# A change to a kernel

A Trainium2 kernel in raw Bass. Each change is traced through the code before it is run; then its result is given, and at the end why.

## The inputs

From the reference program:

~~~python
D_MODEL = 1024
BATCH = 1
SEQ = 128
DEPTH = 2
DEC_BATCH = 1
DEC_SEQ = 512
PAST_LEN = 128
GRID_W = 64
HEAD_DIM = 64
N_HEADS = 8
N_KV_HEADS = 2
ATTN_WIDTH = N_HEADS * HEAD_DIM
KV_WIDTH = N_KV_HEADS * HEAD_DIM
POOL_WIDTH = D_MODEL - ATTN_WIDTH
POOL_WINDOWS = (2, 4, 8, 16)
N_POOL_GROUPS = 4
POOL_GROUP_DIM = POOL_WIDTH // N_POOL_GROUPS
IN_WIDTH = ATTN_WIDTH + 2 * KV_WIDTH + POOL_WIDTH
D_FF = 2816
CONV_WIDTH = 3
Q_BLOCK = 128
ROPE_THETA = 10000.0
EPS = 1e-6
N_MOD = 6
kernel_name = 'hybrid_attn_pool_diffusion_trunk'
_drawn_inputs = setup_inputs
def setup_inputs(seed: int = 0) -> dict:
    key = jax.random.key(seed)
    ks = jax.random.split(key, 24)
    nrm = jax.random.normal
    f32 = jnp.float32
    d = D_MODEL
    return {
        'x_prompt': nrm(ks[0], (BATCH, SEQ, d), f32),
        'x_sample': nrm(ks[1], (DEC_BATCH, DEC_SEQ, d), f32),
        'cache_k': nrm(ks[2], (DEC_BATCH, DEPTH, PAST_LEN, N_KV_HEADS, HEAD_DIM), f32),
        'cache_v': nrm(ks[3], (DEC_BATCH, DEPTH, PAST_LEN, N_KV_HEADS, HEAD_DIM), f32),
        'c': nrm(ks[4], (DEC_BATCH, d), f32),
        'c_ctx': nrm(ks[5], (d,), f32),
        'w_mod': nrm(ks[6], (DEPTH, d, N_MOD * d), f32) * (0.5 * d ** -0.5),
        'b_mod': nrm(ks[7], (DEPTH, N_MOD * d), f32) * 0.01,
        'norm1_g': 1.0 + 0.05 * nrm(ks[8], (DEPTH, d), f32),
        'w_in': nrm(ks[9], (DEPTH, d, IN_WIDTH), f32) * d ** -0.5,
        'q_norm_g': 1.0 + 0.05 * nrm(ks[10], (DEPTH, HEAD_DIM), f32),
        'k_norm_g': 1.0 + 0.05 * nrm(ks[11], (DEPTH, HEAD_DIM), f32),
        'w_pool': nrm(ks[12], (DEPTH, N_POOL_GROUPS, POOL_GROUP_DIM, POOL_GROUP_DIM), f32) * POOL_GROUP_DIM ** -0.5,
        'pool_scale': 1.0 + 0.05 * nrm(ks[13], (DEPTH, POOL_WIDTH), f32),
        'w_out': nrm(ks[14], (DEPTH, d, d), f32) * d ** -0.5,
        'norm2_g': 1.0 + 0.05 * nrm(ks[15], (DEPTH, d), f32),
        'w_up': nrm(ks[16], (DEPTH, d, 2 * D_FF), f32) * d ** -0.5,
        'conv_w': nrm(ks[17], (DEPTH, CONV_WIDTH, 2 * D_FF), f32) * CONV_WIDTH ** -0.5,
        'conv_b': nrm(ks[18], (DEPTH, 2 * D_FF), f32) * 0.01,
        'w_down': nrm(ks[19], (DEPTH, D_FF, d), f32) * D_FF ** -0.5,
        'final_norm_g': 1.0 + 0.05 * nrm(ks[20], (d,), f32),
    }
def setup_inputs(seed=0):
    import zlib
    import numpy as np
    out = dict(_drawn_inputs(seed))
    spreads = {}
    factors = {'cache_k': 8.0,
     'cache_v': 6.665,
     'b_mod': 3.696,
     'q_norm_g': 8.0,
     'pool_scale': 3.926,
     'conv_b': 8.0}
    for name, (base, spread) in spreads.items():
        noise = np.random.default_rng([zlib.crc32(name.encode()), seed]).standard_normal(out[name].shape)
        drawn = base * np.exp(spread * noise) if base else spread * noise
        out[name] = __import__('jax').numpy.asarray(drawn.astype(out[name].dtype))
    for name, factor in factors.items():
        out[name] = (out[name] * factor).astype(out[name].dtype)
    return out
~~~

## The kernel

This version passes the check below. Parts that the changes do not touch are left out, as marked.

~~~python
from contextlib import ExitStack
import numpy as np
import concourse.bass as bass
from concourse import mybir
F32 = mybir.dt.float32
F32R = mybir.dt.float32r
ALU = mybir.AluOpType
ACT = mybir.ActivationFunctionType
AX_X = mybir.AxisListType.X
P = 128
HALF = P // 2
QUAD = 32
# ... lines 13 to 19 left out
def shape_constants(n_prompt, n_sample, head_dim):
    ident = np.eye(P, dtype=np.float32)
# ... lines 22 to 37 left out
    fold = np.tile(np.eye(QUAD), (P // QUAD, P // QUAD))
# ... lines 39 to 41 left out
def build(nc, x_prompt, x_sample, cache_k, cache_v, c, c_ctx, w_mod, b_mod, norm1_g, w_in,
          q_norm_g, k_norm_g, w_pool, pool_scale, w_out, norm2_g, w_up, conv_w, conv_b,
          w_down, final_norm_g, consts, y_prompt, y_sample, new_k, new_v):
    DEPTH, D, IN_WIDTH = w_in.shape
    TP, TS = x_prompt.shape[1], x_sample.shape[1]
    T = TP + TS
# ... lines 48 to 55 left out
    NK = D // P
    NT = T // P
# ... lines 58 to 61 left out
    N_MOD = 6
    SCALE = float(HD) ** -0.5
    assert TP == P and TS % P == 0 and KV == P and PAST == P and NF % NG == 0
    SEG = ((0, 0, TP), (1, TP, T))
# ... lines 66 to 77 left out
    def tile_in(L):
        return L * PER_LAYER
# ... lines 80 to 88 left out
        at = 0 if b == 1 else NH // 2
# ... lines 90 to 96 left out
    GROUP_END = {end: i for i, (end, _, _) in enumerate(GROUPS)}
    with ExitStack() as ctx:
        def sb(name, shape, dt=F32, at=ctx):
            return at.enter_context(nc.sbuf_tensor(name, shape, dt))
        def sem(name):
            return ctx.enter_context(nc.semaphore(name))
# ... lines 103 to 107 left out
        mod_acc = sb("mod_acc", [P, 2, D])
        mod_part = sb("mod_part", [P, 2, D // QUAD])
        n_const = consts.shape[1]
        cst = sb("cst", [P, n_const])
        ident, head_ones, ones = (cst[:, i * P:(i + 1) * P] for i in range(3))
        cos, sin = (cst[:, 3 * P + i * TS:3 * P + (i + 1) * TS] for i in range(2))
        fold = cst[:, n_const - P:n_const]
        edge = cst[:, 3 * P + 2 * TS:n_const - P].rearrange("p (g s e c) -> p g s e c", g=NPOOL, s=2, e=2)
        vec = sb("vec", [P, DEPTH, 3, P])
        mod = sb("mod", [P, DEPTH, N_MOD, 2, NK])
        gain = sb("gain", [P, DEPTH, 2, 2, NK])
# ... lines 119 to 122 left out
        val = sb("val", [P, NT, P])
        k_out = sb("k_out", [P, P])
        sq = sb("sq", [P, 2, T])
        ssum = sb("ssum", [P, T])
        v_feat = sb("v_feat", [P, T])
        prob = [sq[:, 0, :], sq[:, 1, :], v_feat[:, :]]
        small = sb("small", [P, 3, 4])
# ... lines 130 to 136 stand in the diff
        XE_SCALAR, XE_VECTOR = [4, 6], [0, 1, 2, 3, 5, 7]
        with ExitStack() as inputs:
            in_hi = sb("in_hi", [P, NK, T], F32R, at=inputs)
            in_lo = sb("in_lo", [P, NK, T], F32R, at=inputs)
            with ExitStack() as own:
                xin = sb("xin", [P, NT, D], at=own)
# ... lines 143 to 149 stand in the diff
            with ExitStack() as own:
                qk = sb("qk", [P, 3, T], at=own)
                k_rstd = sb("k_rstd", [P, T], at=own)
                keys = sb("keys", [P, T + PAST], at=own)
                q_st = sb("q_st", [P, NH, T], F32R, at=own)
                k_hi = sb("k_hi", [P, KV // HD, T + PAST], F32R, at=own)
                k_lo = sb("k_lo", [P, KV // HD, T + PAST], F32R, at=own)
                rope = sb("rope", [P, 2, TS], at=own)
                prob_t = sb("prob_t", [P, 2, T], at=own)
# ... lines 159 to 161 left out
                U_W = U_S + TS + PAD
# ... lines 163 to 175 left out
        pair = [ctx.enter_context(nc.psum_tensor(f"pair{i}", [P, 2 * 512], F32)) for i in range(4)]
        LIN0 = 512 - EDGE
        lin = [pair[i][:, LIN0:LIN0 + T] for i in range(4)]
        MODP = 832
        V_BMOD, V_CONVB, V_N1, V_N2, V_PS, V_QG, V_KG = (0, 0), (0, 48), (0, 92), (0, 100), (0, 108), (0, 112), (0, 113)
        V_TAP = ((1, 0), (1, NF * 2), (2, 0))
        V_FIN = (2, 44)
        N_ROWS = (114, 88, 52)
        assert 2 * NF == 44 and NK == 8
        def v(L, place, i, n=1):
            return vec[:, L, place[0], ds(place[1] + i, n)]
        s_const, s_rows, s_x = sem("const_loaded"), sem("rows_loaded"), [sem(f"x_loaded{b}") for b in range(5)]
        s_crow = sem("cond_rows_loaded")
        s_vec_t, s_vec = sem("vec_transposed"), sem("vec_ready")
# ... lines 190 to 196 stand in the diff
        s_lin, s_free = sem("lin_done"), sem("lin_free")
        s_gain, s_mfirst = sem("gain_ready"), sem("first_used")
        s_xsq = sem("x_squares_summed")
        s_mraw = [sem(f"mod_loaded{i}") for i in range(2)]
        s_macc, s_mred, s_mod = sem("mod_accumulated"), sem("mod_reduced"), sem("mod_ready")
        s_mpart = sem("mod_part_summed")
        s_sld, s_second = [sem(f"second_loaded{i}") for i in range(2)], sem("second_used")
        s_srow, s_st = sem("second_rows_copied"), sem("second_transposed")
        s_xupd, s_sq, s_ss, s_ss0 = sem("x_updated"), sem("squares_ready"), sem("squares_summed"), sem("sum_cleared")
        s_stat, s_sd, s_rstd, s_bc = sem("stat_done"), sem("std_ready"), sem("rstd_ready"), sem("rstd_spread")
        s_nt, s_hhi, s_h = sem("normed"), sem("h_hi_ready"), sem("h_ready")
# ... lines 208 to 222 left out
        s_first, s_const0 = [sem(f"first_loaded{i}") for i in range(8)], sem("ident_loaded")
# ... lines 224 to 239 left out
        def o_place(G):
            _, b, pairs = GROUPS[G]
            at = ((G // 2 + (1 if b == 0 else 0)) % 2) * 512
            src = pair[3][:, at:at + len(pairs) * P].rearrange("p (t c) -> p t c", t=len(pairs))
# ... lines 244 to 275 left out
        def _(sp):
            def load_w(n, s, src, nk):
                if not isinstance(n, int) or n >= 2:
                    sp.wait_ge(s_wlo, n - 1)
                sp.dma_start(w_raw[:, s, 0:nk, :], src).then_inc(s_raw[s], 16)
            def load_mod(C, k, s):
                if C is None:
                    return
                if not isinstance(k, int) or unit(C, k) >= 2:
                    sp.wait_ge(s_macc, 2 * k + (2 * unit(C, 0) - 2))
                L, ch = C // N_MOD, C % N_MOD
                sp.dma_start(mod_raw[:, s, :], w_mod[L, ds(k * P, P), ch * D:(ch + 1) * D]).then_inc(s_mraw[s], 16)
# ... lines 288 to 299 stand in the diff
            def load_in(L, n):
                load_w(tile_in(L) + n, n % 2, w_in_v[L][:, :, IN_COLUMN[n]:IN_COLUMN[n] + P], NK)
            def load_out(L, m):
                load_w(tile_out(L) + m, m % 2, w_out_v[L][:, :, m * P:(m + 1) * P], NK)
# ... lines 304 to 319 stand in the diff
                if L > 0:
                    sp.wait_ge(s_o, L * NU)
                sp.dma_start(past[:, 0, :], cache_k[0, L].rearrange("t h d -> t (h d)")).then_inc(s_past, 16)
                sp.dma_start(past[:, 1, :], cache_v[0, L].rearrange("t h d -> t (h d)")).then_inc(s_past, 16)
                sp.dma_start(wp[:, :, :], w_pool[L].rearrange("g c d -> c g d")).then_inc(s_wp, 16)
                for n in range(N_IN):
                    if n + 4 < N_IN:
# ... lines 327 to 334 stand in the diff
                        load_mod(4, s, s)
                def load_up(j, L=L, g=0):
                    for s in range(2):
                        load_w(tile_up(L, g) + 2 * j + s, s,
                               w_up_v[L][:, :, ds(s * FF + (g * FG + j) * P, P)], NK)
# ... lines 340 to 352 left out
                for g in range(NG):
                    A, B, C = mlp_chunks(L, g)
# ... lines 355 to 385 left out
            for i, b in enumerate(Y_VECTOR):
                sp.wait_ge(s_yn, i + 1)
                dst = y_prompt[0] if b == 0 else y_sample[0, (b - 1) * P:b * P, :]
                sp.dma_start(dst, yout[:, b, :]).then_inc(s_out, 16)
            sp.wait_ge(s_out, 16 * (NT + 2 * DEPTH))
        @block.gpsimd
        def _(pool):
# ... lines 393 to 418 left out
            for L in range(DEPTH):
# ... lines 420 to 432 left out
                for g in range(NPOOL):
                    pool.wait_ge(s_u, 2 * (L * NPOOL + g + 1))
                    src, lo, hi = u[:, g, :], 0, U_W
                    for r in range(g + 1):
                        left, right = (1, 0) if r == 0 else (2 ** (r - 1), 2 ** (r - 1))
                        lo, hi = lo + left, hi - right
# ... lines 439 to 446 left out
                        src = dst
# ... lines 448 to 484 left out
        def _(act_e):
            def hi(n, s, nk):
                act_e.wait_ge(s_raw[s], 16 * slot_loads(n, s))
                if not isinstance(n, int) or n >= 2:
                    act_e.wait_ge(s_lin, n - 1)
                act_e.activation(w_hi[:, s, 0:nk, :], w_raw[:, s, 0:nk, :], ACT.Copy).then_inc(s_whi, 1)
# ... lines 491 to 519 left out
            def std_b(i):
                act_e.wait_ge(s_stat, i)
                act_e.activation(rtok[:, 0:A_TILES[0]], pair[3][:, 0:A_TILES[0]], ACT.Sqrt, bias=eps[:, 0:1],
                                 scale=1.0 / D).then_inc(s_sd, 1)
            def norm(i, L, which, n, upd, early, after):
# ... lines 525 to 531 left out
                act_e.wait_ge(s_mod, L * N_MOD + 3 * which + 1)
                for k in range(NK):
                    for ci, a, b in SEG_A:
                        act_e.wait_ge(s_nta, (i - 1) * NK + k + 1)
                        act_e.activation(in_hi[:, k, a:b], norm_t[:, k % 2, a:b], ACT.Identity,
                                         bias=mod[:, L, 3 * which, ci, k:k + 1]).then_inc(s_hhia, 1)
# ... lines 538 to 547 left out
                for k in range(NK):
                    for ci, a, b in SEG_B:
                        act_e.wait_ge(s_nt, 2 * (i * NK + k) + 1 + ci)
                        act_e.activation(in_hi[:, k, a:b], norm_t[:, k % 2, a:b], ACT.Identity,
                                         bias=mod[:, L, 3 * which, ci, k:k + 1]).then_inc(s_hhi, 1)
                if early:
                    act_e.wait_ge(s_raw[1], 16 * slot_loads(n + 5, 1))
                    act_e.wait_ge(s_lin, n + 2)
                    act_e.activation(w_hi[:, 1, 0:NK, :], w_raw[:, 1, 0:NK, :], ACT.Copy).then_inc(s_whi, 1)
            for src, at, n, t in ((b_mod, 0, 48, 0), (conv_b, 48, 44, 0), (norm1_g, 92, NK, 0), (norm2_g, 100, NK, 0),
                                  (pool_scale, 108, NPOOL, 0)):
                act_e.dma_start(rows[at:at + n, :, t, :], src.rearrange("l (r c) -> r l c", c=P)).then_inc(s_rows, 16)
# ... lines 560 to 564 left out
            for src, at in ((q_norm_g, 112), (k_norm_g, 113)):
                for i in range(2):
                    act_e.dma_start(rows[at:at + 1, :, 0, i * HD:(i + 1) * HD],
                                    src.rearrange("l (r c) -> r l c", r=1)).then_inc(s_rows, 16)
            for tap, (t, at) in enumerate(V_TAP):
                act_e.dma_start(rows[at:at + 2 * NF, :, t, :],
                                conv_w[:, tap, :].rearrange("l (r c) -> r l c", c=P)).then_inc(s_rows, 16)
            for L in range(DEPTH):
                act_e.dma_start(rows[44:44 + NK, L, 2, :], final_norm_g.rearrange("(r c) -> r c", c=P)).then_inc(s_rows, 16)
            for b in range(NT):
                act_e.wait_ge(s_x[b], 16)
                if b >= 2:
                    act_e.wait_ge(s_xsq, b - 1)
                act_e.activation(mod_raw[:, b % 2, :], xin[:, b, :],
# ... lines 579 to 605 stand in the diff
                def k_std():
                    act_e.wait_ge(s_qst, L * NE + 1)
                    act_e.activation(k_rstd[:, :], lin[2], ACT.Sqrt, bias=eps[:, 0:1], scale=1.0 / HD).then_inc(s_qsd, 1)
                def q_std():
                    act_e.wait_ge(s_qst, (L + 1) * NE)
                    act_e.activation(rq[:, 0, :], pair[3][:, 0:NQ * NT * 2], ACT.Sqrt, bias=eps[:, 1:2],
                                     scale=1.0 / (HD * SCALE ** 2)).then_inc(s_qsd, 1)
                def q_hi(e, heads=(0, 1)):
                    act_e.wait_ge(s_qk, L * NE + e + 1)
                    for i in heads:
                        a = i * HALF
                        act_e.activation(q_st[a:a + HALF, 2 * (e - 1) + i, :], qk[a:a + HALF, e % 3, :],
# ... lines 618 to 624 stand in the diff
                    e = e_of(n)
                    if e is not None:
                        E = L * NE + e
                        if e >= 2:
                            act_e.wait_ge(s_qst, E - 1)
                        elif L > 0:
                            act_e.wait_ge(s_stat, 2 * L)
                        act_e.activation(sq[:, E % 2, :], lin[n % 2], ACT.Square).then_inc(s_qsq, 1)
# ... lines 633 to 636 left out
                        if e == 0:
                            act_e.activation(qk[:, 0, :], lin[n % 2], ACT.Copy).then_inc(s_free, 1)
                        else:
                            act_e.activation(qk[:, e % 3, :], lin[n % 2], ACT.Copy, scale=v(L, V_QG, 0)).then_inc(s_free, 1)
                    elif n == IN_V:
                        act_e.activation(v_feat[:, :], lin[n % 2], ACT.Copy).then_inc(s_free, 1)
# ... lines 643 to 646 left out
                    if n == IN_Q + 1:
# ... lines 648 to 651 left out
                        act_e.activation(val[:, :, :], pair[2][:, 0:T].rearrange("p (t c) -> p t c", t=NT),
                                         ACT.Copy).then_inc(s_val, 1)
                        act_e.activation(keys[:, TP:TP + PAST], pair[2][:, T:T + P], ACT.Copy).then_inc(s_pk, 1)
# ... lines 655 to 658 left out
                        for g in range(KV // HD):
                            for a in (g * HALF, (1 - g) * HALF):
                                act_e.activation(k_hi[a:a + HALF, g, :], keys[g * HALF:(g + 1) * HALF, :],
                                                 ACT.Copy).then_inc(s_ks_hi, 1)
                    if n == IN_Q + 2:
                        act_e.wait_ge(s_kt, L + 1)
                        act_e.activation(k_out[:, :], pair[2][:, T:T + P], ACT.Copy).then_inc(s_kout, 1)
# ... lines 666 to 677 left out
                for i in range(NU + 4):
                    if i < NU:
# ... lines 680 to 684 left out
                        act_e.activation(prob[i % 3][:, 0:nkeys], lin[i % 2][:, 0:nkeys], ACT.Exp,
                                         bias=small[:, i % 3, 0:1], scale=rq_of(0, i),
# ... lines 687 to 698 left out
                    if i - 4 in GROUP_END:
                        src, dst = o_place(GROUP_END[i - 4])
# ... lines 701 to 781 left out
            act_e.wait_ge(s_rstd, i + 1)
# ... lines 783 to 786 left out
        def _(dve):
            def y_copy(m):
                dve.wait_ge(s_yt, m + 1)
                dve.tensor_copy(yout[:, :, m * P:(m + 1) * P],
                                y_place(m).rearrange("p (t c) -> p t c", t=NT)).then_inc(s_ye, 1)
            def o_low(L, G):
                src, dst = o_place(G)
                dve.wait_ge(s_ohi, L * NO + G + 1)
                dve.tensor_tensor(in_lo[dst], src, in_hi[dst].bitcast(F32), ALU.subtract).then_inc(s_olo, 1)
            def lo(n, s, nk):
                dve.wait_ge(s_whi, n + 1)
                if isinstance(n, int) and n in OWN:
                    hi_, lo_ = own_place(n)
                    dve.tensor_tensor(lo_, w_raw[:, s, 0:nk, :], hi_.bitcast(F32), ALU.subtract).then_inc(s_wlo, 1)
                    return
                dve.tensor_tensor(w_lo[:, s, 0:nk, :], w_raw[:, s, 0:nk, :], w_hi[:, s, 0:nk, :].bitcast(F32),
                                  ALU.subtract).then_inc(s_wlo, 1)
# ... lines 804 to 808 left out
            def mod_unit_at(C, k, s, half, first, conds=(0, 1)):
# ... lines 810 to 814 left out
                for ci in conds:
                    if first:
                        dve.tensor_scalar(mod_acc[:, ci, :], mod_raw[:, s, :], cond[:, ci, 0:1], None,
                                          ALU.mult).then_inc(s_macc, 1)
                    else:
                        dve.wait_ge(s_macc, 2 * k + (2 * unit(C, 0) + ci - 1))
                        dve.scalar_tensor_tensor(out=mod_acc[:, ci, :], in0=mod_raw[:, s, :],
                                                 scalar=cond[:, ci, ds(k, 1)], in1=mod_acc[:, ci, :],
                                                 op0=ALU.mult, op1=ALU.add).then_inc(s_macc, 1)
            def mod_part_sums(C):
# ... lines 825 to 829 left out
                dve.tensor_reduce(mod_part[:, :, :].rearrange("p i b -> p (i b)"),
                                  mod_acc[:, :, :].rearrange("p i (b r) -> p (i b) r", r=QUAD), AX_X, ALU.add,
                                  apply_transpose=True).then_inc(s_mpart, 1)
            def mod_finish(C):
                if C is None:
# ... lines 835 to 842 stand in the diff
                        ins = dve.tensor_tensor(mod[:, L, ch, ci, :].rearrange("p (j t) -> p j t", j=2), sums,
                                                v(L, V_BMOD, ch * NK, NK).rearrange("p (j t) -> p j t", j=2), ALU.add)
                else:
                    dve.wait_ge(s_mred, C - 3)
                    for r in range(P // QUAD):
                        rows_ = slice(r * QUAD, (r + 1) * QUAD)
                        sums = pair[2][rows_, MODP:MODP + 2 * D // QUAD].rearrange("p (i k r) -> p i k r", i=2, r=P // QUAD)
                        bias = vec[rows_, L, V_BMOD[0], V_BMOD[1] + ch * NK:V_BMOD[1] + (ch + 1) * NK]
                        ins = dve.tensor_tensor(mod[rows_, L, ch, :, :], sums[:, :, :, r],
                                                bias.rearrange("p (o k) -> p o k", o=1).to_broadcast([QUAD, 2, NK]), ALU.add)
                ins.then_inc(s_mod, 1)
                if ch % 3 == 1:
                    dve.wait_ge(s_mod, C + 1)
                    for ci in range(2):
                        ins = dve.scalar_tensor_tensor(out=gain[:, L, ch // 3, ci, :], in0=mod[:, L, ch, ci, :],
                                                       scalar=1.0, in1=v(L, (V_N1, V_N2)[ch // 3], 0, NK),
                                                       op0=ALU.add, op1=ALU.mult)
                    ins.then_inc(s_gain, 1)
            def norm(i, L, which, n, res, C, early, after):
                def scaled(k, half):
                    for ci, a, b in SEG_A if half == 0 else SEG_B:
                        if k >= 2:
                            if half == 0:
                                dve.wait_ge(s_ha, (i - 1) * NK + k - 1)
                            else:
                                dve.wait_ge(s_h, 2 * (i * NK + k - 2) + 1 + ci)
                        dve.scalar_tensor_tensor(out=norm_t[:, k % 2, a:b], in0=x[:, k, a:b],
                                                 scalar=gain[:, L, which, ci, k:k + 1], in1=lin[3][:, a:b],
                                                 op0=ALU.mult, op1=ALU.mult).then_inc(s_nta if half == 0 else s_nt, 1)
                def low(k, half):
                    for ci, a, b in SEG_A if half == 0 else SEG_B:
                        if half == 0:
                            dve.wait_ge(s_hhia, (i - 1) * NK + k + 1)
                        else:
                            dve.wait_ge(s_hhi, 2 * (i * NK + k) + 1 + ci)
                        dve.scalar_tensor_tensor(out=in_lo[:, k, a:b], in0=norm_t[:, k % 2, a:b],
                                                 scalar=mod[:, L, 3 * which, ci, k:k + 1],
                                                 in1=in_hi[:, k, a:b].bitcast(F32),
                                                 op0=ALU.add, op1=ALU.subtract).then_inc(s_ha if half == 0 else s_h, 1)
# ... lines 882 to 890 left out
                dve.wait_ge(s_gain, 2 * L + which + 1)
# ... lines 892 to 905 left out
                dve.wait_ge(s_bc, i + 1)
# ... lines 907 to 914 left out
            def recip_a(i):
                dve.wait_ge(s_sda, i)
                dve.reciprocal(rtok[:, A_TILES[0]:NT], rtok[:, A_TILES[0]:NT]).then_inc(s_rstda, 1)
            def recip_b(i):
                dve.wait_ge(s_sd, i + 1)
                dve.reciprocal(rtok[:, 0:A_TILES[0]], rtok[:, 0:A_TILES[0]]).then_inc(s_rstd, 1)
# ... lines 921 to 927 left out
            def residual_b(N, s, L, ch, m):
                dve.wait_ge(s_lin, N + 1)
                for ci, a, b in SEG_B:
                    ins = dve.scalar_tensor_tensor(out=x[:, m, a:b], in0=lin[s][:, a:b],
                                                   scalar=mod[:, L, ch, ci, m:m + 1], in1=x[:, m, a:b],
                                                   op0=ALU.mult, op1=ALU.add)
                ins.then_inc(s_xupd, 1)
            def residual(N, s, L, ch, m):
                dve.wait_ge(s_lin, N + 1)
                for ci, a, b in SEG:
                    ins = dve.scalar_tensor_tensor(out=x[:, m, a:b], in0=lin[s][:, a:b],
                                                   scalar=mod[:, L, ch, ci, m:m + 1], in1=x[:, m, a:b],
                                                   op0=ALU.mult, op1=ALU.add)
# ... lines 941 to 949 stand in the diff
                    dve.wait_ge(s_xe, XE_SCALAR.index(k) + 1)
                else:
# ... lines 952 to 975 stand in the diff
                    dve.reciprocal(k_rstd[:, :], k_rstd[:, :]).then_inc(s_qrs, 1)
                    dve.wait_ge(s_qrs, 2 * L + 1)
                    dve.wait_ge(s_free, L * (N_IN - NPOOL) + 1)
                    for d, a, b in ((keys[:, 0:TP], 0, TP), (keys[:, TP + PAST:], TP, T)):
                        ins = dve.scalar_tensor_tensor(out=d, in0=qk[:, 0, a:b], scalar=v(L, V_KG, 0),
                                                       in1=k_rstd[:, a:b], op0=ALU.mult, op1=ALU.mult)
                    ins.then_inc(s_kn, 1)
                    dve.wait_ge(s_kn, L + 1)
                def q_recip():
                    dve.wait_ge(s_qsd, 2 * L + 2)
                    dve.reciprocal(rq[:, 0, :], rq[:, 0, :]).then_inc(s_qrs, 1)
                    dve.wait_ge(s_qrs, 2 * L + 2)
                    dve.tensor_scalar(rq[:, 1, :], rq[:, 0, :], -1.0, None, ALU.mult).then_inc(s_nrq, 1)
# ... lines 989 to 996 left out
                def q_low(e, heads=(0, 1)):
                    for i in heads:
                        a, o = i * HALF, (1 - i) * HALF
                        dve.wait_ge(s_qs_hi, 2 * (L * NQ + e - 1) + i + 1)
                        dve.tensor_tensor(q_st[o:o + HALF, 2 * (e - 1) + i, :], qk[a:a + HALF, e % 3, :],
                                          q_st[a:a + HALF, 2 * (e - 1) + i, :].bitcast(F32),
                                          ALU.subtract).then_inc(s_qs, 1)
# ... lines 1004 to 1010 left out
                def pool_low(g):
                    dve.wait_ge(s_phi, L * NPOOL + g + 1)
                    dve.scalar_tensor_tensor(out=in_lo[:, NQ + g, :], in0=lin[g % 2], scalar=v(L, V_PS, g),
                                             in1=in_hi[:, NQ + g, :].bitcast(F32), op0=ALU.mult,
                                             op1=ALU.subtract).then_inc(s_plo, 1)
                for n in range(N_IN):
                    N = tile_in(L) + n
                    dve.wait_ge(s_lin, N + 1)
                    if n < NPOOL:
                        if n == 0:
                            dve.wait_ge(s_upad, 3 * (L + 1))
                        src = lin[2 if n == 2 else n % 2]
                        dve.tensor_copy(u[:, n, U_P:U_P + TP], src[:, 0:TP]).then_inc(s_u, 1)
                        dve.tensor_copy(u[:, n, U_S:U_S + TS], src[:, TP:T]).then_inc(s_u, 1)
# ... lines 1025 to 1032 left out
                    if n == IN_Q + 1:
                        for g in range(KV // HD):
                            for i, a in enumerate((g * HALF, (1 - g) * HALF)):
                                dve.wait_ge(s_ks_hi, (L * 2 + g) * 2 + 1)
                                own = slice(g * HALF, (g + 1) * HALF)
# ... lines 1038 to 1090 left out
                for g in range(NG):
                    base = tile_up(L, g)
                    A, B, C = mlp_chunks(L, g)
# ... lines 1094 to 1145 left out
            def scaled(b):
                dve.tensor_scalar(yout[:, b, 0:n_copied(b) * P], yout[:, b, 0:n_copied(b) * P], rtok[:, b:b + 1], None, ALU.mult)
                dve.tensor_scalar(yout[:, b, n_copied(b) * P:D], y_rest(b), rtok[:, b:b + 1], None, ALU.mult).then_inc(s_yn, 1)
# ... lines 1149 to 1163 left out
            dve.wait_ge(s_rstd, i + 1)
# ... lines 1165 to 1169 left out
        def _(pe):
# ... lines 1171 to 1177 left out
            def linear(n, s, nk, rhs_hi, rhs_lo, dst=None, wait_k=None, order=None):
                pe.wait_ge(s_wlo, n + 1)
                order = list(order or range(nk))
                for k in order:
                    if wait_k is not None:
                        wait_k(k)
                    ins = split_matmul(lin[s] if dst is None else dst, s, k, rhs_hi, rhs_lo, k, k == order[0], k == order[-1])
                ins.then_inc(s_lin, 1)
            def product(dst, w, rhs, start, stop, halves=HALVES):
# ... lines 1187 to 1195 stand in the diff
                        product(lin[s], w_lo[:, s, k, :], rhs_hi[:, k, :], False, False)
                    wait_lo(k)
                    for s in range(2):
                        ins = product(lin[s], w_hi[:, s, k, :], rhs_lo[:, k, :], False, k == nk - 1)
                        if k == nk - 1:
                            ins.then_inc(s_lin, 1)
            def linear_third(n, nk, rhs_hi, rhs_lo, dst):
                w, w_low = own_place(n)
                pe.wait_ge(s_whi, n + 1)
                for k in range(nk):
                    product(dst, w[:, k, :], rhs_hi[:, k, :], k == 0, False)
                    product(dst, w[:, k, :], rhs_lo[:, k, :], False, False)
                pe.wait_ge(s_wlo, n + 1)
                for k in range(nk):
                    ins = product(dst, w_low[:, k, :], rhs_hi[:, k, :], False, k == nk - 1)
                ins.then_inc(s_lin, 1)
# ... lines 1212 to 1306 left out
            def spread_tiles(tiles):
                for b in tiles:
                    ins = pe.matmul(lin[3][:, b * P:(b + 1) * P], rtok[:, b:b + 1].to_broadcast([P, P]), ident,
                                    start=True, stop=True)
                return ins
            def spread_half(i, half):
                if half == 0:
                    pe.wait_ge(s_rstda, i)
                    spread_tiles(A_TILES).then_inc(s_bca, 1)
                else:
                    pe.wait_ge(s_rstd, i + 1)
                    spread_tiles(B_TILES).then_inc(s_bc, 1)
            def mod_reduce(C):
# ... lines 1320 to 1322 left out
                pe.wait_ge(s_mod, C)
                pe.matmul(pair[2][:, MODP:MODP + 2 * D // QUAD], fold, mod_part[:, :, :].rearrange("p i b -> p (i b)"),
                          start=True, stop=True).then_inc(s_mred, 1)
            def keep_busy(n, dst=pair[2][:, 0:P]):
                for _ in range(n):
                    pe.matmul(dst, ident, ident, start=True, stop=True)
# ... lines 1329 to 1342 left out
            def y_transpose_b(m):
# ... lines 1344 to 1348 left out
                for b in B_TILES:
                    dst = pair[2][:, b * P:(b + 1) * P] if m == NK - 2 else y_rest(b)
                    ins = pe.transpose(dst, yf[:, m % 2, b * P:(b + 1) * P], ident)
                ins.then_inc(s_yt7, 1)
            y_hooks = {(0, 0): lambda: y_transpose(NK - 3), (0, 6): y_transpose_a, (1, 5): lambda: y_transpose_b(NK - 2)}
# ... lines 1354 to 1372 stand in the diff
            pe.wait_ge(s_cond, 1)
            def x_emptied(k):
                if k in XE_SCALAR:
                    pe.wait_ge(s_xe, XE_SCALAR.index(k) + 1)
                else:
                    pe.wait_ge(s_xe_dve, XE_VECTOR.index(k) + 1)
            for k in range(NK):
                if k >= 2:
                    x_emptied(k - 2)
# ... lines 1382 to 1415 stand in the diff
                    ins = product(lin[2], head_ones, sq[:, E % 2, :], True, True)
                else:
                    if E % NE == 1:
                        pe.wait_ge(s_qsd, 2 * (E // NE) + 1)
                    for b in range(NT):
                        c = ((E % NE - 1) * NT + b) * 2
                        ins = pe.matmul(pair[3][:, c:c + 2], sq[:, E % 2, b * P:(b + 1) * P], head_ones[:, 0:P:HD],
                                        start=True, stop=True)
# ... lines 1424 to 1434 stand in the diff
                for n in range(3, N_IN):
                    if n - 2 < IN_K:
                        pe.wait_ge(s_u, 2 * (L * NPOOL + n - 1))
                    else:
                        pe.wait_ge(s_free, L * (N_IN - NPOOL) + n - 1 - IN_K)
# ... lines 1440 to 1450 stand in the diff
                        ins.then_inc(s_st, 1)
                    if n == IN_Q:
                        pe.wait_ge(s_qsd, 2 * L + 1)
                        pe.wait_ge(s_free, L * (N_IN - NPOOL) + IN_V - IN_K + 1)
                        pe.wait_ge(s_past, 32 * (L + 1))
                        for b in range(NT):
                            pe.transpose(pair[2][:, b * P:(b + 1) * P], v_feat[:, b * P:(b + 1) * P], ident)
                        pe.transpose(pair[2][:, T:T + P], past[:, 0, :], ident).then_inc(s_vt, 1)
                    if n == IN_Q + 2:
                        pe.wait_ge(s_pk, L + 1)
                        pe.wait_ge(s_kn, L + 1)
                        pe.transpose(pair[2][:, T:T + P], keys[:, 0:P], ident).then_inc(s_kt, 1)
# ... lines 1463 to 1559 left out
                for g in range(NG):
                    base = tile_up(L, g)
                    A, B, C = mlp_chunks(L, g)
# ... lines 1563 to 1623 left out
~~~

## The check

Each version is built for the chip and then run in the instruction-level simulator with its race detector on. The run must end, and the outputs must be finite and agree with the reference within bounds. A version can fail by a data race, a semaphore race, a deadlock, NaN or inf, wrong values, a read of memory that it has not written, or a refusal by the build. The simulator fills memory that was never written with NaN and refuses most reads of bytes that still belong to an earlier tile. The race detector takes semaphore waits and drains, with what follows from them, as order. Queue order serves between TensorE's matmuls and transposes, except in the row-tile case below; on another engine it does not order a compute instruction's write after an earlier compute instruction's read, whatever the distance. It also counts as data races, when nothing orders them, two engines on one PSUM bank and 32-partition quadrant, reads included; two matmuls from different row tiles of one tiling mode into one bank and quadrant; and two Pool instructions in which different Q7 cores both read or both write the same 16 partitions, the cores being counted from each operand's start partition. A wait on an engine's compute instruction covers its earlier compute instructions. Most reads of SBUF or PSUM bytes last written under another tensor's name are refused, padding included.

## Change 1, to the kernel above

~~~diff
--- before.py
+++ after.py
@@ -130,7 +130,8 @@
         rtok = sb("rtok", [P, NT])
         rq = sb("rq", [P, 2, NQ * NT * 2])
         cond_cols = ssum[:, 0:NK * QUAD].rearrange("p (k r) -> p k r", k=NK)
-        first_rows = mod_acc[:, 1, 0:512]
+        first_rows = mod_acc[:, 1, 0:512].rearrange("p (s c) -> p s c", s=2)
+        first_gain = sb("first_gain", [P, NK])
         second_place = [t[:, :, :].rearrange("p s d -> p (s d)") for t in (mod_raw, mod_acc)]
         second_rows = mod_acc[:, 0, 0:512]
         Y_SCALAR, Y_VECTOR = [4, 1], [3, 0, 2]
@@ -143,7 +144,7 @@
                 rows = sb("rows", [P, DEPTH, 3, P], at=own)
                 cond_rows = sb("cond_rows", [2 * NK, P], at=own)
                 N_FIRST = 6
-                w_first = sb("w_first", [P, N_FIRST, 2 * D], at=own)
+                w_first = sb("w_first", [P, N_FIRST, 2, NK, P], at=own)
                 xhat = xin[:, :, :].rearrange("p b d -> p (b d)").rearrange("p (k t) -> p k t", k=NK)
             with ExitStack() as own:
                 norm_t = sb("norm_t", [P, 2, T], at=own)
@@ -190,7 +191,8 @@
         s_cond, s_eps = sem("cond_ready"), sem("eps_ready")
         s_xt, s_xe, s_xe_dve = sem("x_transposed"), sem("x_evacuated"), sem("x_evacuated_by_vector")
         s_c32, s_c32z = sem("cond_columns_ready"), sem("cond_columns_cleared")
-        s_frow, s_ft = sem("first_rows_copied"), sem("first_transposed")
+        s_frow, s_fcol, s_fmod = sem("first_rows_copied"), sem("first_columns_done"), sem("first_feature_ready")
+        s_fgain, s_ht = sem("first_gain_ready"), sem("h_ready_for_parts")
         s_xhat = sem("x_scaled")
         s_raw = [sem(f"w_loaded{i}") for i in range(2)]
         s_whi, s_wlo = sem("w_hi_ready"), sem("w_lo_ready")
@@ -288,12 +290,14 @@
             def load_first(k):
                 if k >= N_FIRST:
                     sp.wait_ge(s_mfirst, k - N_FIRST + 1)
-                sp.dma_start(w_first[:, k % N_FIRST, :], w_mod[0, k * P:(k + 1) * P, 0:2 * D]).then_inc(s_first[k], 16)
+                for ch in range(2):
+                    src = w_mod[0][:, ch * D + k * P:ch * D + (k + 1) * P].rearrange("(i p) n -> p i n", p=P)
+                    sp.dma_start(w_first[:, k % N_FIRST, ch, :, :], src).then_inc(s_first[k], 16)
             def load_second(k):
                 if k == 0:
                     sp.wait_ge(s_xsq, NT)
                 elif k == 1:
-                    sp.wait_ge(s_ft, 1)
+                    sp.wait_ge(s_fcol, NK)
                 else:
                     sp.wait_ge(s_second, k - 1)
                 sp.dma_start(second_place[k % 2], w_mod[0, k * P:(k + 1) * P, 2 * D:4 * D]).then_inc(s_sld[k % 2], 16)
@@ -304,16 +308,17 @@
             for i, src in enumerate((c_ctx, c.rearrange("a d -> (a d)"))):
                 sp.dma_start(cond_rows[i * NK:(i + 1) * NK, :], src.rearrange("(r c) -> r c", c=P)).then_inc(s_crow, 16)
             sp.dma_start(ident, consts[:, 0:P]).then_inc(s_const0, 16)
+            sp.dma_start(fold, consts[:, n_const - P:n_const]).then_inc(s_const0, 16)
             for b in range(NT):
                 src = x_prompt[0] if b == 0 else x_sample[0, (b - 1) * P:b * P, :]
                 sp.dma_start(xin[:, b, :], src).then_inc(s_x[b], 16)
             for k in range(NK):
                 load_first(k)
-                if k >= NK - 2:
-                    load_in(0, k - (NK - 2))
+                if 1 <= k <= 2:
+                    load_in(0, k - 1)
             for n in range(2, 4):
                 load_in(0, n)
-            sp.dma_start(cst[:, P:n_const], consts[:, P:n_const]).then_inc(s_const, 16)
+            sp.dma_start(cst[:, P:n_const - P], consts[:, P:n_const - P]).then_inc(s_const, 16)
             load_second(0)
             load_second(1)
             for L in range(DEPTH):
@@ -327,8 +332,8 @@
                         load_in(L, n + 4)
                     else:
                         load_out(L, n + 4 - N_IN)
-                    if L == 0 and 1 <= n < NK - 1:
-                        load_second(n + 1)
+                    if L == 0 and 2 <= n < NK:
+                        load_second(n)
                 if L == 0:
                     sp.wait_ge(s_second, NK)
                     for s in range(2):
@@ -579,27 +584,32 @@
                                  ACT.Square, accum_out=rtok[:, b:b + 1]).then_inc(s_xsq, 1)
             for k in XE_SCALAR:
                 act_e.wait_ge(s_xt, k + 1)
-                act_e.activation(x[:, k, :], pair[2 + k % 2][:, 0:T], ACT.Copy).then_inc(s_xe, 1)
+                act_e.activation(x[:, k, :], pair[k % 2][:, 0:T], ACT.Copy).then_inc(s_xe, 1)
             act_e.wait_ge(s_eps, 2)
             act_e.wait_ge(s_xsq, NT)
             act_e.activation(rtok[:, :], rtok[:, :], ACT.Sqrt, bias=eps[:, 0:1], scale=1.0 / D).then_inc(s_sd, 1)
             for L in range(DEPTH):
                 act_e.wait_ge(s_vec_t, L + 2)
                 for t in range(3):
-                    ins = act_e.activation(vec[:, L, t, 0:N_ROWS[t]], pair[2][:, t * P:t * P + N_ROWS[t]], ACT.Copy)
+                    ins = act_e.activation(vec[:, L, t, 0:N_ROWS[t]], pair[L][:, t * P:t * P + N_ROWS[t]], ACT.Copy)
                 ins.then_inc(s_vec, 1)
-            hi(0, 0, NK)
-            act_e.wait_ge(s_mfirst, NK)
-            act_e.activation(first_rows, pair[0][:, 0:512], ACT.Copy).then_inc(s_frow, 1)
-            hi(1, 1, NK)
-            act_e.wait_ge(s_gain, 1)
-            act_e.wait_ge(s_mod, 2)
+            for n in range(2):
+                hi(n, n, NK)
             for k in range(NK):
+                act_e.wait_ge(s_mfirst, k + 1)
+                if k >= 2:
+                    act_e.wait_ge(s_fcol, k - 1)
+                act_e.activation(first_rows[:, k % 2, :], pair[2][:, k % 2 * 512:k % 2 * 512 + 2 * P], ACT.Copy).then_inc(s_frow, 1)
+                act_e.wait_ge(*((s_fmod, k + 1) if k < NK - 1 else (s_gain, 1)))
                 act_e.wait_ge(s_xhat, k + 1)
+                if k >= 2:
+                    act_e.wait_ge(s_h, 2 * (k - 1))
                 for ci, a, b in SEG:
-                    act_e.activation(in_hi[:, k, a:b], xhat[:, k, a:b], ACT.Identity,
+                    act_e.activation(sq[:, k % 2, a:b], xhat[:, k, a:b], ACT.Identity,
                                      scale=gain[:, 0, 0, ci, k:k + 1],
-                                     bias=mod[:, 0, 0, ci, k:k + 1]).then_inc(s_hhi, 1)
+                                     bias=mod[:, 0, 0, ci, k:k + 1]).then_inc(s_ht, 1)
+                act_e.wait_ge(s_ht, 2 * (k + 1))
+                act_e.activation(in_hi[:, k, :], sq[:, k % 2, :], ACT.Copy).then_inc(s_hhi, 2)
             for L in range(DEPTH):
                 if L == 0:
                     hi_own(tile_in(L) + 2)
@@ -618,7 +628,7 @@
                                          ACT.Copy).then_inc(s_qs_hi, 1)
                 for n in range(N_IN):
                     N = tile_in(L) + n
-                    if L == 0 and n == NK:
+                    if L == 0 and n == NK + 1:
                         act_e.wait_ge(s_second, NK)
                         act_e.activation(second_rows, pair[3][:, 512:1024], ACT.Copy).then_inc(s_srow, 1)
                     act_e.wait_ge(s_lin, N + 1)
@@ -835,8 +845,8 @@
                     return
                 L, ch = C // N_MOD, C % N_MOD
                 if C < 4:
-                    dve.wait_ge(s_ft if C < 2 else s_st, 1)
-                    bank = pair[1][:, 0:512] if C < 2 else pair[3][:, 512:1024]
+                    dve.wait_ge(s_st, 1)
+                    bank = pair[3][:, 512:1024]
                     for ci in range(2):
                         at = 2 * (C % 2)
                         sums = bank.rearrange("p (t j r) -> p j t r", t=4, j=4)[:, at:at + 2, :, ci]
@@ -941,9 +951,10 @@
                 ins.then_inc(s_xupd, 1)
             for k in XE_VECTOR:
                 dve.wait_ge(s_xt, k + 1)
-                dve.tensor_copy(x[:, k, :], pair[2 + k % 2][:, 0:T]).then_inc(s_xe_dve, 1)
-            dve.wait_ge(s_sd, 1)
-            dve.reciprocal(rtok[:, :], rtok[:, :]).then_inc(s_rstd, 1)
+                dve.tensor_copy(x[:, k, :], pair[k % 2][:, 0:T]).then_inc(s_xe_dve, 1)
+                if k == XE_VECTOR[-2]:
+                    dve.wait_ge(s_sd, 1)
+                    dve.reciprocal(rtok[:, :], rtok[:, :]).then_inc(s_rstd, 1)
             dve.wait_ge(s_bc, 1)
             for k in range(NK):
                 if k in XE_SCALAR:
@@ -952,24 +963,21 @@
                     dve.wait_ge(s_xe_dve, XE_VECTOR.index(k) + 1)
                 dve.tensor_tensor(xhat[:, k, :], x[:, k, :], lin[3], ALU.mult).then_inc(s_xhat, 1)
             dve.wait_ge(s_vec, 1)
-            lo(0, 0, NK)
-            for C in range(2):
-                mod_finish(C)
-            lo(1, 1, NK)
-            dve.wait_ge(s_gain, 1)
-            dve.wait_ge(s_mod, 2)
+            dve.scalar_tensor_tensor(out=first_gain[:, :], in0=v(0, V_BMOD, NK, NK), scalar=1.0, in1=v(0, V_N1, 0, NK),
+                                     op0=ALU.add, op1=ALU.mult).then_inc(s_fgain, 1)
+            dve.wait_ge(s_fgain, 1)
             for k in range(NK):
-                dve.wait_ge(s_xhat, k + 1)
-                if k >= 2:
-                    dve.wait_ge(s_h, 2 * (k - 1))
-                for ci, a, b in SEG:
-                    dve.tensor_scalar(sq[:, k % 2, a:b], xhat[:, k, a:b], gain[:, 0, 0, ci, k:k + 1],
-                                      mod[:, 0, 0, ci, k:k + 1], ALU.mult, ALU.add).then_inc(s_nt, 1)
-                for ci, a, b in SEG:
-                    dve.wait_ge(s_hhi, 2 * k + 1 + ci)
-                    dve.wait_ge(s_nt, 2 * k + 1 + ci)
-                    dve.tensor_tensor(in_lo[:, k, a:b], sq[:, k % 2, a:b], in_hi[:, k, a:b].bitcast(F32),
-                                      ALU.subtract).then_inc(s_h, 1)
+                dve.wait_ge(s_fcol, k + 1)
+                at = k % 2 * 512 + 2 * P
+                ins = dve.tensor_scalar(mod[:, 0, 0, :, k], pair[2][:, at:at + 2], v(0, V_BMOD, k), None, ALU.add)
+                if k == NK - 1:
+                    ins.then_inc(s_mod, 2)
+                dve.tensor_scalar(gain[:, 0, 0, :, k], pair[2][:, at + 2:at + 4], v(0, V_N1, k), first_gain[:, k:k + 1],
+                                  ALU.mult, ALU.add).then_inc(*((s_fmod, 1) if k < NK - 1 else (s_gain, 1)))
+                if k < 2:
+                    lo(k, k, NK)
+                dve.wait_ge(s_hhi, 2 * (k + 1))
+                dve.tensor_tensor(in_lo[:, k, :], sq[:, k % 2, :], in_hi[:, k, :].bitcast(F32), ALU.subtract).then_inc(s_h, 2)
             for L in range(DEPTH):
                 def k_norm():
                     dve.wait_ge(s_qsd, 2 * L + 1)
@@ -1187,9 +1195,10 @@
                 for a, e in halves:
                     ins = pe.matmul(dst[:, a:e], w, rhs[:, a:e], start=start, stop=stop)
                 return ins
-            def linear_pair(n, nk, rhs_hi, rhs_lo, wait_hi, wait_lo):
+            def linear_pair(n, nk, rhs_hi, rhs_lo, wait_hi, wait_lo, ahead):
                 pe.wait_ge(s_wlo, n + 2)
                 for k in range(nk):
+                    ahead(k)
                     wait_hi(k)
                     for s in range(2):
                         product(lin[s], w_hi[:, s, k, :], rhs_hi[:, k, :], k == 0, False)
@@ -1354,19 +1363,29 @@
             def h_wait(i):
                 return (lambda k: pe.wait_ge(s_hhi, 2 * (i * NK + k + 1)),
                         lambda k: pe.wait_ge(s_h, 2 * (i * NK + k + 1)))
-            def mod_first(k):
-                pe.wait_ge(s_first[k], 16)
-                for j in range(4):
-                    ins = pe.matmul(pair[0][j * QUAD:(j + 1) * QUAD, 0:512], cond_cols[:, k, :],
-                                    w_first[:, k % N_FIRST, j * 512:(j + 1) * 512], start=k == 0, stop=k == NK - 1)
+            def first_sums(k):
+                pe.wait_ge(s_first[k], 16 * 2)
+                if k >= 2:
+                    pe.wait_ge(s_fmod, k - 1)
+                for i in range(NK):
+                    j = i % 4
+                    ins = pe.matmul(pair[2][j * QUAD:(j + 1) * QUAD, k % 2 * 512:k % 2 * 512 + 2 * P].rearrange("p (c n) -> p c n", c=2),
+                                    cond_cols[:, i, :], w_first[:, k % N_FIRST, :, i, :], start=i < 4, stop=i >= 4)
                 ins.then_inc(s_mfirst, 1)
+            def first_columns(k):
+                pe.wait_ge(s_frow, k + 1)
+                at = k % 2 * 512 + 2 * P
+                for ch in range(2):
+                    ins = pe.matmul(pair[2][:, at + 2 * ch:at + 2 * ch + 2], first_rows[:, k % 2, ch * P:(ch + 1) * P], fold[:, 0:2],
+                                    start=True, stop=True)
+                ins.then_inc(s_fcol, 1)
             def mod_second(k):
                 pe.wait_ge(s_sld[k % 2], 16 * (k // 2 + 1))
                 for j in range(4):
                     ins = pe.matmul(pair[3][j * QUAD:(j + 1) * QUAD, 512:1024], cond_cols[:, k, :],
                                     second_place[k % 2][:, j * 512:(j + 1) * 512], start=k == 0, stop=k == NK - 1)
                 ins.then_inc(s_second, 1)
-            pe.wait_ge(s_const0, 16)
+            pe.wait_ge(s_const0, 16 * 2)
             pe.wait_ge(s_crow, 16 * 2)
             pe.transpose(pair[2][:, 0:2 * NK], cond_rows[:, :], ident[0:2 * NK, 0:2 * NK]).then_inc(s_vec_t, 1)
             pe.wait_ge(s_c32, 1)
@@ -1382,34 +1401,22 @@
                 for b in range(NT):
                     if k == 0:
                         pe.wait_ge(s_x[b], 16)
-                    ins = pe.transpose(pair[2 + k % 2][:, b * P:(b + 1) * P], xin[:, b, k * P:(k + 1) * P], ident)
+                    ins = pe.transpose(pair[k % 2][:, b * P:(b + 1) * P], xin[:, b, k * P:(k + 1) * P], ident)
                 ins.then_inc(s_xt, 1)
-                if k == 4:
-                    mod_first(0)
-            mod_first(1)
+            pe.wait_ge(s_rstd, 1)
+            spread_tiles(range(NT)).then_inc(s_bc, 1)
+            first_sums(0)
             N_ROW_DMAS = 5 + 4 + 3 + DEPTH
             pe.wait_ge(s_rows, 16 * N_ROW_DMAS)
             for L in range(DEPTH):
-                if L == 0:
-                    x_emptied(NK - 2)
-                else:
-                    pe.wait_ge(s_vec, L)
+                x_emptied(NK - 2 + L)
                 for t in range(3):
-                    ins = pe.transpose(pair[2][:, t * P:t * P + N_ROWS[t]], rows[0:N_ROWS[t], L, t, :],
+                    ins = pe.transpose(pair[L][:, t * P:t * P + N_ROWS[t]], rows[0:N_ROWS[t], L, t, :],
                                        ident[0:N_ROWS[t], 0:N_ROWS[t]])
                 ins.then_inc(s_vec_t, 1)
-            x_emptied(NK - 1)
-            pe.wait_ge(s_rstd, 1)
-            spread_tiles(range(NT)).then_inc(s_bc, 1)
-            pe.wait_ge(s_vec, DEPTH)
-            for k in range(2, NK):
-                mod_first(k)
-                keep_busy((5, 5, 5, 5, 8, 2)[k - 2])
-            pe.wait_ge(s_frow, 1)
-            for t in range(4):
-                ins = pe.transpose(pair[1][:, t * P:(t + 1) * P], first_rows[:, t * P:(t + 1) * P], ident)
-            ins.then_inc(s_ft, 1)
-            keep_busy(7)
+            first_columns(0)
+            first_sums(1)
+            first_columns(1)
             def q_stat(E):
                 pe.wait_ge(s_qsq, E + 1)
                 if E % NE == 0:
@@ -1424,11 +1431,15 @@
                 ins.then_inc(s_qst, 1)
             for L in range(DEPTH):
                 if L == 0:
-                    pe.wait_ge(s_mod, 2)
-                    linear_pair(tile_in(L), NK, in_hi, in_lo, *h_wait(2 * L))
+                    pe.wait_ge(s_vec, DEPTH)
+                    def first_ahead(k):
+                        if k >= 1 and k + 1 < NK:
+                            first_columns(k + 1)
+                        if k + 2 < NK:
+                            first_sums(k + 2)
+                    linear_pair(tile_in(L), NK, in_hi, in_lo, *h_wait(2 * L), first_ahead)
+                    linear_third(tile_in(L) + 2, NK, in_hi, in_lo, lin[2])
                     mod_second(0)
-                    linear_third(tile_in(L) + 2, NK, in_hi, in_lo, lin[2])
-                    mod_second(1)
                 else:
                     first_three(2 * L, tile_in(L), [(w_hi[:, s, :, :], w_lo[:, s, :, :]) for s in range(2)] + [w_third_in],
                                 False)
@@ -1440,11 +1451,11 @@
                     linear(tile_in(L) + n, n % 2, NK, in_hi, in_lo)
                     if n > 0 and e_of(n - 1) is not None:
                         q_stat(L * NE + e_of(n - 1))
-                    if L == 0 and n < NK:
-                        mod_second(n - 1)
-                        if n == NK - 1:
-                            mod_second(n)
-                    if L == 0 and n == NK:
+                    if L == 0 and n <= NK:
+                        mod_second(n - 2)
+                        if n == NK:
+                            mod_second(n - 1)
+                    if L == 0 and n == NK + 1:
                         pe.wait_ge(s_srow, 1)
                         for t in range(4):
                             ins = pe.transpose(pair[3][:, 512 + t * P:512 + (t + 1) * P], second_rows[:, t * P:(t + 1) * P], ident)
~~~

### Trace

1. Hunks in order.
- `first_rows` becomes [P,2,256] over `mod_acc[:,1,0:512]`; `first_gain` [P,8] is new; `w_first` becomes [P,6,2,8,128].
- `s_ft` goes; `s_fcol`, `s_fmod`, `s_fgain`, `s_ht` arrive.
- SP: `load_first` issues two DMAs per k; `load_second(1)` waits on `s_fcol`; `fold` loads early; second loads move one tile later.
- ACT: x and vec evacuations use `pair[0]`/`pair[1]`; the first-norm loop copies sums, writes `sq`, increments `s_ht`, then writes `in_hi` with `s_hhi` += 2.
- DVE: evacuation places and the `rtok` reciprocal move; a per-feature mod/gain loop replaces the old `sq` loop.
- PE: `first_sums`, `first_columns` and `ahead` replace `mod_first`; `mod_second` shifts.

2. Shapes. `w_first` holds 6*2*8*128 = 12288 fp32, the same as 6*2048. `first_gain` adds 32 bytes. The growth is small.

3. Do the sums accumulate properly? In `first_sums(k)`, i=0..3 start quadrants 0..3 and i=4..7 add to them, in bank k%2 of `pair[2]`, columns 0:256. The Trainium skill's PSUM page says a starting matmul clears only its bank and written quadrants, so the four groups stay independent. Each group is closed before `first_columns(k)` starts in columns 256:260. The output [32,2,128] matches the moving [128,2,128].

4. Does the column product give the right value? `fold[p,0:2]` is 1 where p%32 is 0 or 1, so the [128,128] by [128,2] product sums the four quadrants for both conditions. `first_rows` has all 128 partitions written by ACT. `fold` is loaded on `s_const0`, and PE waits for 32. This is sound.

5. Bank sharing in `pair[2]`. For k=2, `first_sums(2)` waits `s_fmod` >= 1, which follows both DVE reads of feature 0; `first_columns(0)` had waited `s_frow` >= 1. For k=7 it waits `s_fmod` >= 6; DVE increments it seven times, k=0..6. ACT rewrites `first_rows` slot 0 at k=2 after `s_fcol` >= 1. Ordered.

6. Is PE blocked by this order? Before `linear_pair`: sums 0, columns 0, sums 1, columns 1. At k=0, `first_sums(2)` wants `s_fmod` 1, available after columns 0. At k=1, `first_columns(2)` wants `s_frow` 3; ACT reaches its k=2 copy after `s_fmod` 2 and `s_xhat` 2, then needs `s_hhi` work only from itself. DVE k=1 follows `s_hhi` 2. At k=5, `first_sums(7)` wants `s_fmod` 6, from DVE feature 5. No cycle here.

7. `sq` reuse in the new loop. ACT writes slot k%2 with `s_ht` and waits `s_ht` 2(k+1) before its own read. DVE reads after `s_hhi` 2(k+1). ACT at k=2 waits `s_h` >= 2, so DVE has read slot 0. Closed.

8. Early evacuation. PE k=6 waits `x_emptied(4)`, by ACT; DVE waits `s_sd` after k=5, and ACT gives it after k=6, which PE can transpose without `s_rstd`. PE k=7 needs DVE's k=5 copy, already issued before that wait. The reciprocal is reachable. The vec transposes use `pair[L]` after `x_emptied(6+L)`, and `linear_pair` waits `s_vec` 2.

9. Second loads. `load_second(1)` overwrites `mod_acc` after `s_fcol` 8, hence after the last read of `first_rows`. `mod_second(0)` follows tile 2, n=3 gives 1, and n=8 gives 6 and 7. SP issues load k at n=k for k=2..7. ACT collects at n=9, which exists with N_IN = 10. Consistent.

10. The removed DVE block is listed for what went with it: waits on `s_gain`, `s_mod`, `s_xhat`, `s_h`, `s_hhi`, `s_nt`, and increments of `s_nt` and `s_h`. `s_h` still gains 16 (eight times 2), `s_hhi` gains 16, `s_mod` gains 2 and `s_gain` gains 1. What of `s_nt`? The old line was `ALU.mult, ALU.add).then_inc(s_nt, 1)`, two per k, so 16 over the first norm. The new loop increments `s_ht` instead; nothing in the new first norm touches `s_nt`.

11. Who reads `s_nt` later? The unchanged ACT `norm` has `act_e.wait_ge(s_nt, 2 * (i * NK + k) + 1 + ci)`. The index follows `h_wait(2 * L)`: i=0 is the open-coded first norm, and `norm` starts at i=1, as `(i - 1) * NK` on `s_nta` confirms. At i=1, k=0, ci=0 the wait is for 17. In the old version 16 stood there, and the first `scaled(0, 1)` made 17. Now the count is 0 when norm 1 begins.

12. Could DVE reach 17 alone? `scaled(k, 1)` adds two per k: k=0 and k=1 bring `s_nt` to 4. For k=2 DVE waits `s_h` >= 2*(8+0)+1 = 17, while `s_h` stands at 16. Raising it takes `low(0, 1)`, which waits `s_hhi` >= 17, and that comes from the very ACT instruction blocked on `s_nt` 17. Even if all eight k could run, the sixteenth increment gives 16, one short. The call lines of `norm` are left out, but they are unchanged and balanced at base 16 before.

13. Remaining points: `s_nta`, `s_ha` and `s_hhia` count from `(i - 1) * NK` and are not shifted. Pool's waits before clearing `u` are left out. Neither alters the missing 16.

14. Weighing: the new PSUM sharing and SBUF reuse are ordered by the printed waits. The missing 16 on `s_nt` is certain on every schedule: ACT, DVE and then PE stop in layer 0's second norm. The forecast is a deadlock.

Verdict before the run: it deadlocks (chance of passing: 3 in 100).

### Result

The version deadlocked.

~~~text
DeadlockException: Deadlock detected!
simulate(): machine quiescent with 64 timeline(s) still parked — deadlock:
  core 0 I-14305: parked on SemWait { wait: SyncWait { sync_type: semaphore, id: 126, ant_name: Some("w_lo_ready"), wait_mode: sem_ge_reg, wait_value: None, wait_reg: Some("SP_tmp_167") }, receive_overhead_ns: 0 }
  core 0 I-14349: parked on SemWait { wait: SyncWait { sync_type: semaphore, id: 223, ant_name: Some("silu_ready"), wait_mode: sem_ge_reg, wait_value: None, wait_reg: Some("Pool_tmp_887") }, receive_overhead_ns: 8 }
  core 0 I-1717: parked on SemWait { wait: SyncWait { sync_type: semaphore, id: 151, ant_name: Some("normed"), wait_mode: sem_ge_imm, wait_value: Some(17), wait_reg: None }, receive_overhead_ns: 8 }
[cut]
~~~

## Trying a fix

Steps 10 to 12 found this fault: `normed` is `s_nt`, and the parked wait for 17 is ACT's `2 * (i * NK + k) + 1 + ci` at i=1. `s_nt` now starts at norm 1, so the repair rebases that wait to `i - 1`, as `s_nta` already does.

~~~diff
--- before.py
+++ after.py
@@ -553,5 +553,5 @@
                 for k in range(NK):
                     for ci, a, b in SEG_B:
-                        act_e.wait_ge(s_nt, 2 * (i * NK + k) + 1 + ci)
+                        act_e.wait_ge(s_nt, 2 * ((i - 1) * NK + k) + 1 + ci)
                         act_e.activation(in_hi[:, k, a:b], norm_t[:, k % 2, a:b], ACT.Identity,
                                          bias=mod[:, L, 3 * which, ci, k:k + 1]).then_inc(s_hhi, 1)
~~~

At norm 1 the wait becomes 1, which the first `scaled(0, 1)` supplies, and each later norm adds 16 as before. `s_hhi` and `s_h` keep their base of 16 and need no shift. A left-out reader of `s_nt` could still use the old base, though every visible reader is this one line. A race or wrong value hidden behind the deadlock is the other risk; the printed waits show none, so a pass is likely. Chance of passing: 82 in 100.

The patched version passed the check.

The run confirms that rebasing this wait ends the deadlock and that no fault the check can see lay behind it. The patched version was not run on a chip. The patch cures the fault: ACT again waits for the DVE write it reads, with no extra order and no part of the change given up. The two increments per k rest on `SEG_B`, which is left out. No other printed reader of `s_nt` needs mending.

## Why change 1 failed

The deciding rule, that a wait on an absolute count passes only when the semaphore has reached that value, comes from the code and the message. Before the change, the removed DVE loop kept the base of this wait right. A chip would hang too: the Trainium skill's page on hangs names unsatisfiable semaphore waits as a cause (not run).

The trace in hindsight. The forecast was right. Steps 10 to 12 decided it: they listed what left with the removed DVE block, found the old base in ACT's `norm`, and showed that DVE could not make up the count. Step 12 leaned on left-out call lines of `norm`, and its two increments per k agree with the wait formulas, `SEG_B` itself not being printed. Step 13 left Pool's waits open. The patched version keeps the PSUM sharing, `sq` reuse and load order that steps 3 to 9 closed, so its pass settles those doubts for the checker.

To carry over. When a change alters how often a semaphore is incremented, recount its total and compare it with the absolute base in every later wait on that semaphore.
